# A change to a kernel

A Trainium2 kernel in Tile. Each change is traced through the code before it is run; then its result is given, and at the end why.

## The inputs

From the reference program:

~~~python
D_MODEL = 1024
BATCH = 1
SEQ = 1024
DEPTH = 2
MIX_WIDTH = D_MODEL
A_HEADS = 4
A_HEAD_DIM = MIX_WIDTH // 2 // A_HEADS
A_WIDTH = A_HEADS * A_HEAD_DIM
B_HEADS = 4
B_HEAD_DIM = MIX_WIDTH // 2 // B_HEADS
B_WIDTH = B_HEADS * B_HEAD_DIM
IN_AB = A_WIDTH + 2 * B_WIDTH
CONV_WIDTH = 31
POOL_WINDOWS = (2, 4, 8, 16)
C_GROUPS = len(POOL_WINDOWS)
C_GROUP_DIM = D_MODEL // C_GROUPS
D_FF = int(math.ceil((8 * D_MODEL / 3) / 256) * 256)
N_EVEN = (DEPTH + 1) // 2
N_ODD = DEPTH // 2
RMS_EPS = 1e-6
LN_EPS = 1e-5
kernel_name = "hybrid_fnet_conformer_poolformer_encoder"
_drawn_inputs = setup_inputs
def setup_inputs(seed: int = 0) -> dict:
    key = jax.random.key(seed)
    ks = jax.random.split(key, 20)
    f32 = jnp.float32
    nrm = lambda k, shape, fan_in: jax.random.normal(k, shape, f32) * (fan_in ** -0.5)
    gain = lambda k, shape: 1.0 + 0.05 * jax.random.normal(k, shape, f32)
    return {
        "x": jax.random.normal(ks[0], (BATCH, SEQ, D_MODEL), f32),
        "norm_mix_g": gain(ks[1], (DEPTH, D_MODEL)),
        "norm_ffn_g": gain(ks[2], (DEPTH, D_MODEL)),
        "w_in_ab": nrm(ks[3], (N_EVEN, D_MODEL, IN_AB), D_MODEL),
        "fnet_map": nrm(ks[4], (N_EVEN, A_HEADS, A_HEAD_DIM, A_HEAD_DIM), A_HEAD_DIM),
        "conv_w": nrm(ks[5], (N_EVEN, CONV_WIDTH, B_WIDTH), CONV_WIDTH),
        "conv_b": 0.02 * jax.random.normal(ks[6], (N_EVEN, B_WIDTH), f32),
        "conv_ln_g": gain(ks[7], (N_EVEN, B_WIDTH)),
        "conv_ln_b": 0.02 * jax.random.normal(ks[8], (N_EVEN, B_WIDTH), f32),
        "w_out_ab": nrm(ks[9], (N_EVEN, MIX_WIDTH, D_MODEL), MIX_WIDTH),
        "pool_map": nrm(ks[10], (N_ODD, C_GROUPS, C_GROUP_DIM, C_GROUP_DIM), C_GROUP_DIM),
        "pool_scale": 1.0 + 0.1 * jax.random.normal(ks[11], (N_ODD, D_MODEL), f32),
        "ffn_w_gate": nrm(ks[12], (DEPTH, D_MODEL, D_FF), D_MODEL),
        "ffn_w_up": nrm(ks[13], (DEPTH, D_MODEL, D_FF), D_MODEL),
        "ffn_w_down": nrm(ks[14], (DEPTH, D_FF, D_MODEL), D_FF),
        "final_g": gain(ks[15], (D_MODEL,)),
    }
def setup_inputs(seed=0):
    import zlib
    import numpy as np
    out = dict(_drawn_inputs(seed))
    spreads = {}
    factors = {'conv_b': 3.744, 'conv_ln_b': 7.314}
    for name, (base, spread) in spreads.items():
        noise = np.random.default_rng([zlib.crc32(name.encode()), seed]).standard_normal(out[name].shape)
        drawn = base * np.exp(spread * noise) if base else spread * noise
        out[name] = __import__('jax').numpy.asarray(drawn.astype(out[name].dtype))
    for name, factor in factors.items():
        out[name] = (out[name] * factor).astype(out[name].dtype)
    return out
~~~

## The kernel

This version passes the check below.

~~~python
import math
from contextlib import ExitStack
import numpy as np
import concourse.bass as bass
import concourse.tile as tile
from concourse import mybir
from concourse._compat import with_exitstack
F32 = mybir.dt.float32
F32R = mybir.dt.float32r
AF = mybir.ActivationFunctionType
ALU = mybir.AluOpType
PSUM = bass.MemoryType.PSUM
P = 128
S = 1024
D = 1024
KD = D // P
FF = 2816
NF = FF // P
TH = 512
TAPS = 31
PAD = TAPS // 2
UW = S + 2 * PAD
GROUPS = [4, 4, 4, 4, 4, 2]
WINDOWS = (2, 4, 8, 16)
RMS_EPS = 1e-6
LN_EPS = 1e-5
HALVES = (slice(0, TH), slice(TH, S))
V_MIX, V_FFN, V_FIN, V_CB, V_LG, V_LB, V_PS = 0, 16, 32, 40, 44, 48, 52
NV = 60
@with_exitstack
def trunk(ctx: ExitStack, tc: tile.TileContext, xT, vecs, cw, w_in, w_out, fmap, pmap,
          wg, wu, wd, cen_m, dft_h, dft_l, seq_h, seq_l, out):
    nc = tc.nc
    const = ctx.enter_context(tc.tile_pool(name="const", bufs=1))
    psum = ctx.enter_context(tc.tile_pool(name="psum", bufs=1, space=PSUM))
    arena = ctx.enter_context(tc.tile_pool(name="arena", bufs=1))
    def big(name, dt=F32, shape=(P, 1024)):
        return arena.tile(list(shape), dt, tag="big", name=name, bufs=30)
    def wide(name, cols=UW, dt=F32):
        return arena.tile([P, cols], dt, tag="wide", name=name, bufs=4)
    def half(name, dt=F32):
        return arena.tile([P, TH], dt, tag="half", name=name, bufs=8)
    def small(name, dt=F32):
        return arena.tile([P, TH], dt, tag="ln", name=name, bufs=4)
    def bank(tag="ps"):
        return psum.tile([P, TH], F32, tag=tag, name=tag, bufs=4 if tag == "ps" else 2)
    TT = nc.vector.tensor_tensor
    STT = nc.vector.scalar_tensor_tensor
    vec = const.tile([P, NV], F32, name="vec")
    nc.gpsimd.dma_start(vec, vecs)
    cwt = const.tile([P, 4, TAPS], F32, name="cwt")
    nc.gpsimd.dma_start(cwt, cw)
    ones = const.tile([P, P], F32, name="ones")
    nc.vector.memset(ones, 1.0 / P)
    onesd = const.tile([P, P], F32, name="onesd")
    nc.vector.memset(onesd, 1.0 / D)
    cen = const.tile([P, P], F32, name="cen")
    nc.gpsimd.dma_start(cen, cen_m)
    eps = const.tile([P, 2], F32, name="eps")
    nc.vector.memset(eps[:, 0:1], RMS_EPS)
    nc.vector.memset(eps[:, 1:2], LN_EPS)
    gneg = const.tile([P, NV], F32, name="gneg")
    nc.vector.tensor_scalar(out=gneg, in0=vec, scalar1=-0.5, scalar2=None, op0=ALU.mult)
    def split(hi, lo, src, eng=None):
        nc.scalar.copy(hi, src)
        (eng or nc.vector).tensor_tensor(out=lo, in0=src, in1=hi.bitcast(F32), op=ALU.subtract)
    def mm3(ps, lhs, rhs, start, stop):
        (lh, ll), (rh, rl) = lhs, rhs
        nc.tensor.matmul(ps, lh, rh, start=start, stop=False)
        nc.tensor.matmul(ps, lh, rl, start=False, stop=False)
        nc.tensor.matmul(ps, ll, rh, start=False, stop=stop)
    def load_w(src, cols=1024, eng=None, q=nc.sync):
        raw = arena.tile([P, 1024], F32, tag="raw", name="raw", bufs=2)
        q.dma_start(raw[:, :cols], src)
        wh = arena.tile([P, 1024], F32R, tag="w", name="wh", bufs=6)
        wl = arena.tile([P, 1024], F32R, tag="w", name="wl", bufs=6)
        split(wh[:, :cols], wl[:, :cols], raw[:, :cols], eng)
        return wh, wl
    def wslice(w, i):
        return w[0][:, i * P:(i + 1) * P], w[1][:, i * P:(i + 1) * P]
    def rsqrt2(ps, e, alloc):
        y, v = alloc("y"), alloc("v")
        nc.scalar.activation(y, ps, AF.Abs_reciprocal_sqrt, bias=eps[:, e:e + 1])
        STT(out=v, in0=ps, scalar=(RMS_EPS, LN_EPS)[e], in1=y, op0=ALU.add, op1=ALU.mult)
        TT(out=v, in0=v, in1=y, op=ALU.mult)
        STT(out=v, in0=v, scalar=-3.0, in1=y, op0=ALU.add, op1=ALU.mult)
        return v
    def sq_acc(acc, src, first):
        if first:
            nc.scalar.activation(acc, src, AF.Square)
        else:
            sq = half("sq")
            nc.scalar.activation(sq, src, AF.Square)
            TT(out=acc, in0=acc, in1=sq, op=ALU.add)
    def inv_from(acc):
        ps = bank("lnp")
        nc.tensor.matmul(ps, onesd, acc, start=True, stop=True)
        return rsqrt2(ps, 0, half)
    def inv_rms(xs, t):
        acc = half("acc")
        for k in range(KD):
            sq_acc(acc, xs[k][:, HALVES[t]], k == 0)
        return inv_from(acc)
    gx_h = [big(f"gxh{k}", F32R) for k in range(KD)]
    gx_l = [big(f"gxl{k}", F32R) for k in range(KD)]
    xin = [big(f"xin{k}") for k in range(KD)]
    def load_x(t, eng):
        for k in range(KD):
            eng.dma_start(xin[k][:, HALVES[t]], xT[k][:, HALVES[t]])
        return [xin[k][:, HALVES[t]] for k in range(KD)]
    def split_x(t, xin):
        hs = HALVES[t]
        for k in range(KD):
            g = gneg[:, V_MIX + k:V_MIX + k + 1]
            nc.scalar.activation(gx_h[k][:, hs], xin[k], AF.Copy, scale=g)
            STT(out=gx_l[k][:, hs], in0=xin[k], scalar=g, in1=gx_h[k][:, hs].bitcast(F32),
                op0=ALU.mult, op1=ALU.subtract)
    def acc_x(xin):
        acc = half("acc")
        for k in range(KD):
            sq_acc(acc, xin[k], k == 0)
        return acc
    def in_w(m, q=nc.sync):
        return load_w(w_in[m], q=q)
    def in_mm(w, t):
        ps = bank()
        for k in range(KD):
            mm3(ps, wslice(w, k), (gx_h[k][:, HALVES[t]], gx_l[k][:, HALVES[t]]), k == 0, k == KD - 1)
        return ps
    invs = [None, None]
    us = [wide(f"u{c}") for c in range(4)]
    for u in us:
        nc.gpsimd.memset(u[:, 0:PAD], 0.0)
        nc.gpsimd.memset(u[:, PAD + S:UW], 0.0)
    def vg(c, t, wv, wgt):
        vg_evac(c, t, in_mm(wv, t), in_mm(wgt, t))
    def vg_evac(c, t, pv, pg):
        vt, g = half("vt"), half("g")
        TT(out=vt, in0=pv, in1=invs[t], op=ALU.mult)
        TT(out=g, in0=pg, in1=invs[t], op=ALU.mult)
        nc.scalar.activation(g, g, AF.Sigmoid)
        TT(out=us[c][:, PAD + t * TH:PAD + (t + 1) * TH], in0=vt, in1=g, op=ALU.mult)
    xin0 = load_x(0, nc.sync)
    wv = in_w(4, nc.scalar)
    split_x(0, xin0)
    pv = [in_mm(wv, 0)]
    wgt = in_w(8, nc.scalar)
    xin1 = load_x(1, nc.sync)
    pg = [in_mm(wgt, 0)]
    acc = acc_x(xin0)
    split_x(1, xin1)
    invs[0] = inv_from(acc)
    pv.append(in_mm(wv, 1))
    acc = acc_x(xin1)
    pg.append(in_mm(wgt, 1))
    invs[1] = inv_from(acc)
    for t in range(2):
        vg_evac(0, t, pv[t], pg[t])
    for c in range(1, 4):
        w1 = in_w(4 + c), in_w(8 + c)
        for t in range(2):
            vg(c, t, *w1)
    df_hl = half("df_hl", F32R)
    df_h, df_l = df_hl[:, 0:2 * P], df_hl[:, 2 * P:4 * P]
    nc.gpsimd.dma_start(df_h, dft_h)
    nc.gpsimd.dma_start(df_l, dft_l)
    fm_h, fm_l = load_w(fmap, 512)
    tb_h = [big(f"tbh{i}", F32R, (P, 2, 4, P)) for i in range(2)]
    tb_l = [big(f"tbl{i}", F32R, (P, 2, 4, P)) for i in range(2)]
    for i in range(2):
        ps = bank()
        mm3(ps, (df_h[:, i * P:(i + 1) * P], df_l[:, i * P:(i + 1) * P]),
            (fm_h[:, :512], fm_l[:, :512]), True, True)
        psv = ps.rearrange("p (h e) -> p h e", h=4)
        for hh in range(2):
            pv = psv[:, 2 * hh:2 * hh + 2, :]
            nc.scalar.copy(tb_h[hh][:, :, i, :], pv)
            TT(out=tb_l[hh][:, :, i, :], in0=pv, in1=tb_h[hh][:, :, i, :].bitcast(F32), op=ALU.subtract)
    for dst in tb_h + tb_l:
        nc.vector.tensor_scalar(out=dst[:, :, 2:4, :], in0=dst[:, :, 0:2, :].bitcast(F32),
                                scalar1=-1.0, scalar2=None, op0=ALU.mult)
    sq_h, sq_l = [None] * 4, [None] * 4
    def load_seq(c):
        sq_h[c], sq_l[c] = big(f"sqh{c}", F32R), big(f"sql{c}", F32R)
        nc.gpsimd.dma_start(sq_h[c], seq_h[c])
        nc.gpsimd.dma_start(sq_l[c], seq_l[c])
    load_seq(0)
    load_seq(1)
    z_h, z_l = [], []
    for h in range(4):
        w = in_w(h)
        at = big("at")
        for t in range(2):
            TT(out=at[:, HALVES[t]], in0=in_mm(w, t), in1=invs[t], op=ALU.mult)
        zs = half("zs")
        z_h.append(big("zh", F32R))
        z_l.append(big("zl", F32R))
        q = [at[:, a * 256:(a + 1) * 256] for a in range(4)]
        z0, z1 = zs[:, 0:256], zs[:, 256:512]
        TT(out=z0, in0=q[0], in1=q[2], op=ALU.add)
        TT(out=z1, in0=q[1], in1=q[3], op=ALU.add)
        TT(out=q[0], in0=q[0], in1=q[2], op=ALU.subtract)
        TT(out=q[1], in0=q[1], in1=q[3], op=ALU.subtract)
        TT(out=q[2], in0=z0, in1=z1, op=ALU.add)
        TT(out=q[3], in0=z0, in1=z1, op=ALU.subtract)
        split(z_h[h], z_l[h], at)
    load_seq(2)
    load_seq(3)
    PLAN = ([(2, 1)], [(0, 1), (1, 2)], [(3, 1)], [(0, 1), (1, 0)])
    yb_h = [big(f"ybh{k}", F32R) for k in range(4)] + [None] * 4
    yb_l = [big(f"ybl{k}", F32R) for k in range(4)] + [None] * 4
    for cp in range(2):
        for h in range(4):
            yv_h = yb_h[h].rearrange("p (d c) -> p c d", c=4)
            yv_l = yb_l[h].rearrange("p (d c) -> p c d", c=4)
            wcs = []
            for c in (2 * cp, 2 * cp + 1):
                ps = bank()
                psv = ps.rearrange("p (j n) -> p j n", j=2)
                for j in range(2):
                    n = len(PLAN[c])
                    for i, (zi, tb) in enumerate(PLAN[c]):
                        o = zi * 256 + j * P
                        rhs = tuple(tt[h // 2][:, h % 2, tb:tb + 2, :].rearrange("p a e -> p (a e)")
                                    for tt in (tb_h, tb_l))
                        mm3(psv[:, j, :], (z_h[h][:, o:o + P], z_l[h][:, o:o + P]), rhs, i == 0, i == n - 1)
                wh, wl = half("wch", F32R), half("wcl", F32R)
                nc.scalar.copy(wh, ps)
                TT(out=wl, in0=ps, in1=wh.bitcast(F32), op=ALU.subtract)
                wcs.append((wh, wl))
            ps = bank()
            psv = ps.rearrange("p (c n) -> p c n", c=2)
            for ci, (wh, wl) in enumerate(wcs):
                c = 2 * cp + ci
                n = 0
                for j in range(2):
                    for r in range(2):
                        o = (j * 2 + r) * P
                        g = (r * 2 + j) * 256
                        mm3(psv[:, ci, :], (wh[:, o:o + P], wl[:, o:o + P]),
                            (sq_h[c][:, g:g + 256], sq_l[c][:, g:g + 256]), n == 0, n == 3)
                        n += 1
            nc.scalar.copy(yv_h[:, 2 * cp:2 * cp + 2, :], psv)
            TT(out=yv_l[:, 2 * cp:2 * cp + 2, :], in0=psv,
               in1=yv_h[:, 2 * cp:2 * cp + 2, :].bitcast(F32), op=ALU.subtract)
    xs = [big(f"x{k}") for k in range(KD)]
    for k in range(KD):
        nc.sync.dma_start(xs[k], xT[k])
    def op_one(hf, w, m, t):
        ks = range(4 * hf, 4 * hf + 4)
        ps = bank()
        for k in ks:
            mm3(ps, wslice(w, (k % 4) * 2 + m % 2),
                (yb_h[k][:, HALVES[t]], yb_l[k][:, HALVES[t]]), k == ks[0], k == ks[-1])
        TT(out=xs[m][:, HALVES[t]], in0=ps, in1=xs[m][:, HALVES[t]], op=ALU.add)
    for mp in range(4):
        w = load_w(w_out[mp])
        for m in (2 * mp, 2 * mp + 1):
            for t in range(2):
                op_one(0, w, m, t)
    def conv_dve(c):
        acc = psum.tile([P, S], F32, tag="acc", name="acc", bufs=1)
        cv = []
        for i in range(TAPS - 1):
            wv = cwt[:, c, i:i + 1]
            src = us[c][:, i:i + S]
            if i == 0:
                nc.vector.tensor_scalar(out=acc, in0=src, scalar1=wv,
                                        scalar2=vec[:, V_CB + c:V_CB + c + 1],
                                        op0=ALU.mult, op1=ALU.add)
            else:
                STT(out=acc, in0=src, scalar=wv, in1=acc, op0=ALU.mult, op1=ALU.add)
        for t in range(2):
            cv.append(arena.tile([P, TH], F32, tag="cv", name="cv", bufs=4))
            o = TAPS - 1 + t * TH
            STT(out=cv[t], in0=us[c][:, o:o + TH], scalar=cwt[:, c, TAPS - 1:TAPS],
                in1=acc[:, HALVES[t]], op0=ALU.mult, op1=ALU.add)
        return cv
    def conv_pool(c):
        cv = []
        for t in range(2):
            a = arena.tile([P, TH], F32, tag="cv", name="cv", bufs=4)
            cv.append(a)
            for i in range(TAPS):
                wv = cwt[:, c, i:i + 1]
                src = us[c][:, i + t * TH:i + (t + 1) * TH]
                if i == 0:
                    nc.gpsimd.tensor_scalar(out=a, in0=src, scalar1=wv,
                                            scalar2=vec[:, V_CB + c:V_CB + c + 1],
                                            op0=ALU.mult, op1=ALU.add)
                else:
                    pr = arena.tile([P, TH], F32, tag="pr", name="pr", bufs=2)
                    nc.gpsimd.tensor_scalar(out=pr, in0=src, scalar1=wv, scalar2=None, op0=ALU.mult)
                    nc.gpsimd.tensor_tensor(out=a, in0=a, in1=pr, op=ALU.add)
        return cv
    def conv_ln(c, cv):
        yb_h[4 + c], yb_l[4 + c] = big(f"ybh{4 + c}", F32R), big(f"ybl{4 + c}", F32R)
        for t in range(2):
            hs = HALVES[t]
            ps = bank("lnp")
            nc.tensor.matmul(ps, cen, cv[t], start=True, stop=True)
            sq = small("sq")
            nc.scalar.activation(sq, ps, AF.Square)
            ps2 = bank("lnp")
            nc.tensor.matmul(ps2, ones, sq, start=True, stop=True)
            rs = rsqrt2(ps2, 1, small)
            TT(out=rs, in0=ps, in1=rs, op=ALU.mult)
            sv = small("sv")
            nc.scalar.activation(sv, rs, AF.Silu, bias=vec[:, V_LB + c:V_LB + c + 1],
                                 scale=gneg[:, V_LG + c:V_LG + c + 1])
            split(yb_h[4 + c][:, hs], yb_l[4 + c][:, hs], sv)
    cvs = [conv_pool(0)] + [None] * 3
    for c in range(1, 4):
        cvs[c] = conv_dve(c)
        conv_ln(c, cvs[c])
        if c == 1:
            conv_ln(0, cvs[0])
    for t in range(2):
        for mp in range(4):
            w = load_w(w_out[4 + mp])
            for m in (2 * mp, 2 * mp + 1):
                op_one(1, w, m, t)
    def ffn(layer):
        h_h = [big(f"hh{k}", F32R) for k in range(KD)]
        h_l = [big(f"hl{k}", F32R) for k in range(KD)]
        gcol = V_FFN + 8 * layer
        for t in range(2):
            inv = inv_rms(xs, t)
            for k in range(KD):
                hf = half("hf")
                STT(out=hf, in0=xs[k][:, HALVES[t]], scalar=gneg[:, gcol + k:gcol + k + 1],
                    in1=inv, op0=ALU.mult, op1=ALU.mult)
                split(h_h[k][:, HALVES[t]], h_l[k][:, HALVES[t]], hf)
        acts = {}
        def gate_up(f):
            g_w = load_w(wg[layer, f])
            u_w = load_w(wu[layer, f])
            alloc = wide if f % 4 == 0 else big
            a_h, a_l = alloc("ah", dt=F32R), alloc("al", dt=F32R)
            acts[f] = (a_h, a_l)
            for t in range(2):
                hs = HALVES[t]
                pg, pu = bank(), bank()
                for ps, w in ((pg, g_w), (pu, u_w)):
                    for k in range(KD):
                        mm3(ps, wslice(w, k), (h_h[k][:, hs], h_l[k][:, hs]), k == 0, k == KD - 1)
                s = half("s")
                nc.scalar.activation(s, pg, AF.Silu)
                TT(out=s, in0=pu, in1=s, op=ALU.mult)
                split(a_h[:, hs], a_l[:, hs], s)
        offs = [sum(GROUPS[:i]) for i in range(len(GROUPS))]
        def down(gi):
            gk = GROUPS[gi]
            base = offs[gi] * P * D
            def wload(mp):
                n = P * gk * 256
                src = wd[layer, base + mp * n:base + (mp + 1) * n].rearrange("(p q) -> p q", p=P)
                return load_w(src, gk * 256)
            def one(w, m, t):
                hs = HALVES[t]
                ps = bank()
                for i in range(gk):
                    a_h, a_l = acts[offs[gi] + i]
                    mm3(ps, wslice(w, i * 2 + m % 2), (a_h[:, hs], a_l[:, hs]), i == 0, i == gk - 1)
                TT(out=xs[m][:, hs], in0=ps, in1=xs[m][:, hs], op=ALU.add)
            if gi == len(GROUPS) - 1:
                for t in range(2):
                    for mp in range(4):
                        w = wload(mp)
                        for m in (2 * mp, 2 * mp + 1):
                            one(w, m, t)
            else:
                for mp in range(4):
                    w = wload(mp)
                    for m in (2 * mp, 2 * mp + 1):
                        for t in range(2):
                            one(w, m, t)
        ends = {offs[i] + GROUPS[i] - 1: i for i in range(len(GROUPS))}
        for f in range(NF):
            gate_up(f)
            if f - 1 in ends:
                down(ends[f - 1])
        down(len(GROUPS) - 1)
    ffn(0)
    invs = [inv_rms(xs, t) for t in range(2)]
    M = 8
    HW = S + 2 * M
    for g, w in enumerate(WINDOWS):
        pw = load_w(pmap[g], 512)
        pairs = []
        for kk in range(2):
            k = 2 * g + kk
            hp = wide("hp", HW)
            nc.gpsimd.memset(hp[:, 0:M], 0.0)
            nc.gpsimd.memset(hp[:, M + S:HW], 0.0)
            for t in range(2):
                STT(out=hp[:, M + t * TH:M + (t + 1) * TH], in0=xs[k][:, HALVES[t]],
                    scalar=gneg[:, V_MIX + 8 + k:V_MIX + 8 + k + 1], in1=invs[t],
                    op0=ALU.mult, op1=ALU.mult)
            cur, width, step = hp, HW, 1
            while step < w:
                nxt = wide("pw", HW)
                width -= step
                TT(out=nxt[:, 0:width], in0=cur[:, 0:width], in1=cur[:, step:step + width], op=ALU.add)
                cur, step = nxt, 2 * step
            off = M - w // 2
            d = big("pd")
            hv = hp[:, M:M + S]
            STT(out=d, in0=cur[:, off:off + S], scalar=1.0 / w, in1=hv, op0=ALU.mult, op1=ALU.subtract)
            for pos in list(range(w // 2)) + list(range(S - w // 2 + 1, S)):
                cnt = min(pos + w // 2, S) - max(pos - w // 2, 0)
                STT(out=d[:, pos:pos + 1], in0=cur[:, off + pos:off + pos + 1], scalar=1.0 / cnt,
                    in1=hv[:, pos:pos + 1], op0=ALU.mult, op1=ALU.subtract)
            dh, dl = big("dh", F32R), big("dl", F32R)
            split(dh, dl, d)
            pairs.append((dh, dl))
        for mi in range(2):
            m = 2 * g + mi
            for t in range(2):
                hs = HALVES[t]
                ps = bank()
                for kk in range(2):
                    mm3(ps, wslice(pw, kk * 2 + mi), (pairs[kk][0][:, hs], pairs[kk][1][:, hs]),
                        kk == 0, kk == 1)
                STT(out=xs[m][:, hs], in0=ps, scalar=vec[:, V_PS + m:V_PS + m + 1], in1=xs[m][:, hs],
                    op0=ALU.mult, op1=ALU.add)
    ffn(1)
    for t in range(2):
        hs = HALVES[t]
        inv = inv_rms(xs, t)
        for k in range(KD):
            o = half("o")
            STT(out=o, in0=xs[k][:, hs], scalar=gneg[:, V_FIN + k:V_FIN + k + 1], in1=inv,
                op0=ALU.mult, op1=ALU.mult)
            nc.sync.dma_start(out[k][:, hs], o)
def _round_f32r(a):
    b = np.ascontiguousarray(a, np.float32).view(np.uint32).astype(np.uint64)
    b = (b + 0x7FF + ((b >> 12) & 1)) & 0xFFFFF000
    return b.astype(np.uint32).view(np.float32)
def _pair(a):
    hi = _round_f32r(a.astype(np.float32))
    return hi, (a.astype(np.float32) - hi).astype(np.float32)
def _tables():
    i = np.arange(P)
    ang = 2.0 * np.pi * np.outer(i, i) / P
    norm = 1.0 / math.sqrt(S * P)
    dft = np.concatenate([np.sin(ang), np.cos(ang)], 1)
    b = np.arange(256)
    d = np.arange(256)
    blocks = []
    for c in range(4):
        th = 2.0 * np.pi * ((np.outer(b, 4 * d + c)) % S) / S
        for fn in (np.cos, np.sin):
            m = fn(th) * norm
            for j in range(2):
                blocks.append(m[j * P:(j + 1) * P])
    seq = np.concatenate(blocks, 1).reshape(P, 4, 1024).transpose(1, 0, 2)
    return _pair(dft) + _pair(seq)
def _cols(v):
    return np.ascontiguousarray(v.reshape(-1, P).T)
def kernel(**inputs):
    import concourse.bacc as _bacc
    from concourse.bass_utils import run_bass_kernel_spmd as _run
    f = {k: np.ascontiguousarray(v) for k, v in inputs.items()}
    a = {}
    a["xT"] = np.ascontiguousarray(f["x"][0].T).reshape(KD, P, S)
    a["vecs"] = np.concatenate(
        [_cols(f["norm_mix_g"]), _cols(f["norm_ffn_g"]), _cols(f["final_g"]), _cols(f["conv_b"]),
         _cols(f["conv_ln_g"]), _cols(f["conv_ln_b"]), _cols(f["pool_scale"])], 1)
    a["cw"] = np.ascontiguousarray(f["conv_w"][0].reshape(TAPS, 4, P).transpose(2, 1, 0))
    def tiles(w, mw):
        k, m = w.shape
        return np.ascontiguousarray(
            w.reshape(k // P, P, m // mw, mw).transpose(2, 1, 0, 3)).reshape(m // mw, P, k // P * mw)
    a["w_in"] = tiles(f["w_in_ab"][0], P)
    wo = f["w_out_ab"][0]
    a["w_out"] = np.concatenate([tiles(wo[:512], 256), tiles(wo[512:], 256)], 0)
    a["fmap"] = np.ascontiguousarray(f["fnet_map"][0].transpose(1, 0, 2)).reshape(P, 512)
    a["pmap"] = np.stack([tiles(f["pool_map"][0, g], 256)[0] for g in range(4)])
    a["wg"] = np.stack([tiles(f["ffn_w_gate"][l], P) for l in range(2)])
    a["wu"] = np.stack([tiles(f["ffn_w_up"][l], P) for l in range(2)])
    wd = []
    for l in range(2):
        parts, o = [], 0
        for g in GROUPS:
            parts.append(tiles(f["ffn_w_down"][l, o * P:(o + g) * P], 256).reshape(-1))
            o += g
        wd.append(np.concatenate(parts))
    a["wd"] = np.stack(wd)
    a["cen"] = (np.eye(P) - 1.0 / P).astype(np.float32)
    a["dft_h"], a["dft_l"], a["seq_h"], a["seq_l"] = _tables()
    nc = _bacc.Bacc("TRN2", target_bir_lowering=False, num_devices=1)
    arrays, args = {}, []
    for name, v in a.items():
        v = np.ascontiguousarray(v)
        arrays[f"in_{name}"] = v
        args.append(nc.dram_tensor(f"in_{name}", v.shape, mybir.dt.from_np(v.dtype), kind="ExternalInput").ap())
    args.append(nc.dram_tensor("out_0", (KD, P, S), F32, kind="ExternalOutput").ap())
    with tile.TileContext(nc) as tc:
        trunk(tc, *args)
    r = _run(nc, [arrays], core_ids=[0])
    got = np.asarray(r.results[0]["out_0"]).reshape(D, S)
    return np.ascontiguousarray(got.T).reshape(1, S, D)
~~~

## The check

Each version is built for the chip and then run in the instruction-level simulator with its race detector on. The run must end, and the outputs must be finite and agree with the reference within bounds. A version can fail by a data race, a semaphore race, a deadlock, NaN or inf, wrong values, a read of memory that it has not written, or a refusal by the build. The simulator fills memory that was never written with NaN and refuses most reads of bytes that still belong to an earlier tile. Tile gives a tile its slot at its first write; tiles of one tag take their slots in the order in which the code first writes them, while other ready work may be reordered; a deadlock over slots is found when the kernel is built.

## Change 1, to the kernel above

~~~diff
--- before.py
+++ after.py
@@ -20,7 +20,8 @@
 TAPS = 31
 PAD = TAPS // 2
 UW = S + 2 * PAD
-GROUPS = [4, 4, 4, 4, 4, 2]
+WW = 1056
+GROUPS = [6, 6, 6, 4]
 WINDOWS = (2, 4, 8, 16)
 RMS_EPS = 1e-6
 LN_EPS = 1e-5
@@ -29,17 +30,18 @@
 NV = 60
 @with_exitstack
 def trunk(ctx: ExitStack, tc: tile.TileContext, xT, vecs, cw, w_in, w_out, fmap, pmap,
-          wg, wu, wd, cen_m, dft_h, dft_l, seq_h, seq_l, out):
+          wg, wu, wd, cen_m, pcnt, dft_h, dft_l, seq_h, seq_l, out):
     nc = tc.nc
     const = ctx.enter_context(tc.tile_pool(name="const", bufs=1))
+    dram = ctx.enter_context(tc.tile_pool(name="dram", bufs=1, space=bass.MemoryType.DRAM))
     psum = ctx.enter_context(tc.tile_pool(name="psum", bufs=1, space=PSUM))
     arena = ctx.enter_context(tc.tile_pool(name="arena", bufs=1))
     def big(name, dt=F32, shape=(P, 1024)):
-        return arena.tile(list(shape), dt, tag="big", name=name, bufs=30)
-    def wide(name, cols=UW, dt=F32):
-        return arena.tile([P, cols], dt, tag="wide", name=name, bufs=4)
+        return arena.tile(list(shape), dt, tag="big", name=name, bufs=29)
+    def wide(name, cols=1024, dt=F32):
+        return arena.tile([P, WW], dt, tag="wide", name=name, bufs=4)[:, :cols]
     def half(name, dt=F32):
-        return arena.tile([P, TH], dt, tag="half", name=name, bufs=8)
+        return arena.tile([P, TH], dt, tag="half", name=name, bufs=7)
     def small(name, dt=F32):
         return arena.tile([P, TH], dt, tag="ln", name=name, bufs=4)
     def bank(tag="ps"):
@@ -54,6 +56,9 @@
     nc.vector.memset(ones, 1.0 / P)
     onesd = const.tile([P, P], F32, name="onesd")
     nc.vector.memset(onesd, 1.0 / D)
+    pc = const.tile([P, 4 * 2 * 2 * 8], F32, name="pc")
+    nc.gpsimd.dma_start(pc, pcnt)
+    hsave = const.tile([P, KD, 16], F32, name="hsave")
     cen = const.tile([P, P], F32, name="cen")
     nc.gpsimd.dma_start(cen, cen_m)
     eps = const.tile([P, 2], F32, name="eps")
@@ -64,22 +69,28 @@
     def split(hi, lo, src, eng=None):
         nc.scalar.copy(hi, src)
         (eng or nc.vector).tensor_tensor(out=lo, in0=src, in1=hi.bitcast(F32), op=ALU.subtract)
+    marks = [(0, None)]
+    def paced(ins, rows):
+        mark = next((m for n, m in marks if n >= rows), marks[-1][1])
+        tc.add_manual_dep(ins.ins, mark.ins.name, mybir.DependencyInfo(
+            mybir.DependencyClass.Sync, mybir.DependencyReason.DATA), reason="pace")
     def mm3(ps, lhs, rhs, start, stop):
         (lh, ll), (rh, rl) = lhs, rhs
         nc.tensor.matmul(ps, lh, rh, start=start, stop=False)
         nc.tensor.matmul(ps, lh, rl, start=False, stop=False)
-        nc.tensor.matmul(ps, ll, rh, start=False, stop=stop)
-    def load_w(src, cols=1024, eng=None, q=nc.sync):
+        mm = nc.tensor.matmul(ps, ll, rh, start=False, stop=stop)
+        marks.append((marks[-1][0] + 3 * ps.free_size(), mm))
+    def wtile(name):
+        return arena.tile([P, 1024], F32R, tag="w", name=name, bufs=6)
+    def load_w(src, cols=1024, eng=None, q=nc.sync, alloc=wtile):
         raw = arena.tile([P, 1024], F32, tag="raw", name="raw", bufs=2)
         q.dma_start(raw[:, :cols], src)
-        wh = arena.tile([P, 1024], F32R, tag="w", name="wh", bufs=6)
-        wl = arena.tile([P, 1024], F32R, tag="w", name="wl", bufs=6)
+        wh, wl = alloc("wh"), alloc("wl")
         split(wh[:, :cols], wl[:, :cols], raw[:, :cols], eng)
         return wh, wl
     def wslice(w, i):
         return w[0][:, i * P:(i + 1) * P], w[1][:, i * P:(i + 1) * P]
-    def rsqrt2(ps, e, alloc):
-        y, v = alloc("y"), alloc("v")
+    def rsqrt2(ps, e, y, v):
         nc.scalar.activation(y, ps, AF.Abs_reciprocal_sqrt, bias=eps[:, e:e + 1])
         STT(out=v, in0=ps, scalar=(RMS_EPS, LN_EPS)[e], in1=y, op0=ALU.add, op1=ALU.mult)
         TT(out=v, in0=v, in1=y, op=ALU.mult)
@@ -89,13 +100,13 @@
         if first:
             nc.scalar.activation(acc, src, AF.Square)
         else:
-            sq = half("sq")
+            sq = half("sq")[:, :src.shape[-1]]
             nc.scalar.activation(sq, src, AF.Square)
             TT(out=acc, in0=acc, in1=sq, op=ALU.add)
     def inv_from(acc):
         ps = bank("lnp")
         nc.tensor.matmul(ps, onesd, acc, start=True, stop=True)
-        return rsqrt2(ps, 0, half)
+        return rsqrt2(ps, 0, half("y"), half("v"))
     def inv_rms(xs, t):
         acc = half("acc")
         for k in range(KD):
@@ -128,7 +139,7 @@
             mm3(ps, wslice(w, k), (gx_h[k][:, HALVES[t]], gx_l[k][:, HALVES[t]]), k == 0, k == KD - 1)
         return ps
     invs = [None, None]
-    us = [wide(f"u{c}") for c in range(4)]
+    us = [wide(f"u{c}", UW) for c in range(4)]
     for u in us:
         nc.gpsimd.memset(u[:, 0:PAD], 0.0)
         nc.gpsimd.memset(u[:, PAD + S:UW], 0.0)
@@ -156,6 +167,7 @@
     invs[1] = inv_from(acc)
     for t in range(2):
         vg_evac(0, t, pv[t], pg[t])
+    u0_rows = marks[-1][0]
     for c in range(1, 4):
         w1 = in_w(4 + c), in_w(8 + c)
         for t in range(2):
@@ -258,181 +270,264 @@
         for m in (2 * mp, 2 * mp + 1):
             for t in range(2):
                 op_one(0, w, m, t)
-    def conv_dve(c):
+    def cv_half():
+        return arena.tile([P, TH], F32, tag="cv", name="cv", bufs=6)
+    def tap(c, i, t=None):
+        o, n = (i, S) if t is None else (i + t * TH, TH)
+        return us[c][:, o:o + n], cwt[:, c, i:i + 1]
+    def conv_dve(c, halves, taps, rest=(None, None)):
         acc = psum.tile([P, S], F32, tag="acc", name="acc", bufs=1)
-        cv = []
-        for i in range(TAPS - 1):
-            wv = cwt[:, c, i:i + 1]
-            src = us[c][:, i:i + S]
-            if i == 0:
-                nc.vector.tensor_scalar(out=acc, in0=src, scalar1=wv,
-                                        scalar2=vec[:, V_CB + c:V_CB + c + 1],
-                                        op0=ALU.mult, op1=ALU.add)
-            else:
-                STT(out=acc, in0=src, scalar=wv, in1=acc, op0=ALU.mult, op1=ALU.add)
-        for t in range(2):
-            cv.append(arena.tile([P, TH], F32, tag="cv", name="cv", bufs=4))
-            o = TAPS - 1 + t * TH
-            STT(out=cv[t], in0=us[c][:, o:o + TH], scalar=cwt[:, c, TAPS - 1:TAPS],
-                in1=acc[:, HALVES[t]], op0=ALU.mult, op1=ALU.add)
-        return cv
-    def conv_pool(c):
-        cv = []
-        for t in range(2):
-            a = arena.tile([P, TH], F32, tag="cv", name="cv", bufs=4)
-            cv.append(a)
-            for i in range(TAPS):
-                wv = cwt[:, c, i:i + 1]
-                src = us[c][:, i + t * TH:i + (t + 1) * TH]
+        cv = [cv_half() for _ in range(2)]
+        for t in halves:
+            dst = acc if t is None else acc[:, HALVES[t]]
+            for i in range(taps):
+                src, wv = tap(c, i, t)
                 if i == 0:
-                    nc.gpsimd.tensor_scalar(out=a, in0=src, scalar1=wv,
+                    nc.vector.tensor_scalar(out=dst, in0=src, scalar1=wv,
                                             scalar2=vec[:, V_CB + c:V_CB + c + 1],
                                             op0=ALU.mult, op1=ALU.add)
                 else:
+                    STT(out=dst, in0=src, scalar=wv, in1=dst, op0=ALU.mult, op1=ALU.add)
+            for h in (range(2) if t is None else (t,)):
+                if rest[h] is None:
+                    src, wv = tap(c, taps, h)
+                    STT(out=cv[h], in0=src, scalar=wv, in1=acc[:, HALVES[h]], op0=ALU.mult, op1=ALU.add)
+                else:
+                    TT(out=cv[h], in0=acc[:, HALVES[h]], in1=rest[h], op=ALU.add)
+        return cv
+    def conv_pool(c, taps, rows, step, bias):
+        cv = []
+        for t in range(2):
+            a = cv_half()
+            cv.append(a)
+            for i in taps:
+                src, wv = tap(c, i, t)
+                if i == taps[0]:
+                    ins = nc.scalar.activation(a, src, AF.Identity, scale=wv, bias=bias)
+                else:
                     pr = arena.tile([P, TH], F32, tag="pr", name="pr", bufs=2)
-                    nc.gpsimd.tensor_scalar(out=pr, in0=src, scalar1=wv, scalar2=None, op0=ALU.mult)
+                    ins = nc.scalar.activation(pr, src, AF.Copy, scale=wv)
                     nc.gpsimd.tensor_tensor(out=a, in0=a, in1=pr, op=ALU.add)
-        return cv
+                paced(ins, rows)
+                rows += step
+        return cv, rows
     def conv_ln(c, cv):
         yb_h[4 + c], yb_l[4 + c] = big(f"ybh{4 + c}", F32R), big(f"ybl{4 + c}", F32R)
+        a, b = [small("lna") for _ in range(2)], [small("lnb") for _ in range(2)]
+        for t in range(2):
+            ps = bank("lnp")
+            nc.tensor.matmul(ps, cen, cv[t], start=True, stop=True)
+            nc.scalar.activation(a[t], ps, AF.Square)
+            nc.scalar.copy(cv[t], ps)
+        for t in range(2):
+            ps = bank("lnp")
+            nc.tensor.matmul(ps, ones, a[t], start=True, stop=True)
+            rsqrt2(ps, 1, a[t], b[t])
+            TT(out=b[t], in0=cv[t], in1=b[t], op=ALU.mult)
         for t in range(2):
             hs = HALVES[t]
-            ps = bank("lnp")
-            nc.tensor.matmul(ps, cen, cv[t], start=True, stop=True)
-            sq = small("sq")
-            nc.scalar.activation(sq, ps, AF.Square)
-            ps2 = bank("lnp")
-            nc.tensor.matmul(ps2, ones, sq, start=True, stop=True)
-            rs = rsqrt2(ps2, 1, small)
-            TT(out=rs, in0=ps, in1=rs, op=ALU.mult)
-            sv = small("sv")
-            nc.scalar.activation(sv, rs, AF.Silu, bias=vec[:, V_LB + c:V_LB + c + 1],
+            nc.scalar.activation(a[t], b[t], AF.Silu, bias=vec[:, V_LB + c:V_LB + c + 1],
                                  scale=gneg[:, V_LG + c:V_LG + c + 1])
-            split(yb_h[4 + c][:, hs], yb_l[4 + c][:, hs], sv)
-    cvs = [conv_pool(0)] + [None] * 3
-    for c in range(1, 4):
-        cvs[c] = conv_dve(c)
-        conv_ln(c, cvs[c])
-        if c == 1:
-            conv_ln(0, cvs[0])
-    for t in range(2):
+            split(yb_h[4 + c][:, hs], yb_l[4 + c][:, hs], a[t])
+    DT = 16
+    cv0, rows = conv_pool(0, range(TAPS), u0_rows, 3500, vec[:, V_CB:V_CB + 1])
+    rest3, rows = conv_pool(3, range(DT, TAPS), rows, 4000, 0.0)
+    cv1 = conv_dve(1, (None,), TAPS - 1)
+    conv_ln(1, cv1)
+    conv_ln(0, cv0)
+    cv2 = conv_dve(2, (None,), TAPS - 1)
+    conv_ln(2, cv2)
+    cv3 = conv_dve(3, (0, 1), DT, rest3)
+    conv_ln(3, cv3)
+    turn = [0]
+    def pair():
+        turn[0] += 1
+        i = turn[0] % 4
+        if i == 3:
+            ps = psum.tile([P, 2 * TH], F32, tag="acc", name="acc", bufs=1)
+            return ps[:, :TH], ps[:, TH:]
+        tag = "lnp" if i == 2 else "ps"
+        return bank(tag), bank(tag)
+    def single():
+        turn[0] += 1
+        return bank(("ps", "lnp", "ps")[turn[0] % 3])
+    a_dram = [[dram.tile([P, S], F32, name=f"a{layer}_{f}") for f in range(NF)] for layer in range(2)]
+    def norm(lo, hi):
+        n = hi - lo
+        acc = half("acc")
+        for k in range(KD):
+            sq_acc(acc[:, :n], xs[k][:, lo:hi], k == 0)
+        ps = bank("lnp")[:, :n]
+        nc.tensor.matmul(ps, onesd, acc[:, :n], start=True, stop=True)
+        return rsqrt2(ps, 0, half("y")[:, :n], half("v")[:, :n])
+    def h_make(layer, hs_, t):
+        inv = norm(t * TH, (t + 1) * TH)
+        gcol = V_FFN + 8 * layer
+        for k in range(KD):
+            hf = half("hf")
+            STT(out=hf, in0=xs[k][:, HALVES[t]], scalar=gneg[:, gcol + k:gcol + k + 1],
+                in1=inv, op0=ALU.mult, op1=ALU.mult)
+            split(hs_[0][k][:, HALVES[t]], hs_[1][k][:, HALVES[t]], hf)
+    def gu_w(layer, f, **kw):
+        return load_w(wg[layer, f], **kw), load_w(wu[layer, f], **kw)
+    def gate_up(layer, f, hs_, ws, ts):
+        for t in ts:
+            hs = HALVES[t]
+            banks = pair()
+            for ps, w in zip(banks, ws):
+                for k in range(KD):
+                    mm3(ps, wslice(w, k), (hs_[0][k][:, hs], hs_[1][k][:, hs]), k == 0, k == KD - 1)
+            a = half("s")
+            nc.scalar.activation(a, banks[0], AF.Silu)
+            TT(out=a, in0=banks[1], in1=a, op=ALU.mult)
+            nc.gpsimd.dma_start(a_dram[layer][f][:, hs], a)
+    OFFS = [sum(GROUPS[:i]) for i in range(len(GROUPS))]
+    def load_a(layer, f, alloc):
+        raw = arena.tile([P, 1024], F32, tag="raw", name="raw", bufs=2)
+        nc.sync.dma_start(raw, a_dram[layer][f])
+        ah, al = alloc("ah", dt=F32R), alloc("al", dt=F32R)
+        split(ah, al, raw)
+        return ah, al
+    def wd_src(layer, gi, m):
+        n = P * GROUPS[gi] * P
+        o = OFFS[gi] * P * D + m * n
+        return wd[layer, o:o + n].rearrange("(p q) -> p q", p=P)
+    def down_one(acts, w, m, lo, hi):
+        ps = single()[:, :hi - lo]
+        for i, (ah, al) in enumerate(acts):
+            mm3(ps, wslice(w, i), (ah[:, lo:hi], al[:, lo:hi]), i == 0, i == len(acts) - 1)
+        TT(out=xs[m][:, lo:hi], in0=ps, in1=xs[m][:, lo:hi], op=ALU.add)
+    def down(layer, blocks, after_block):
+        last = len(GROUPS) - 1
+        def alloc_of(gi, i):
+            return wide if layer and gi % 2 == 0 and i < 2 else big
+        acts = [load_a(layer, i, alloc_of(0, i)) for i in range(GROUPS[0])]
+        for gi in range(last):
+            nxt = []
+            for m in range(KD):
+                w = load_w(wd_src(layer, gi, m), GROUPS[gi] * P)
+                for t in range(2):
+                    down_one(acts, w, m, t * TH, (t + 1) * TH)
+                if m >= 1 and len(nxt) < GROUPS[gi + 1]:
+                    i = len(nxt)
+                    nxt.append(load_a(layer, OFFS[gi + 1] + i, alloc_of(gi + 1, i)))
+            acts = nxt
+        n = GROUPS[last] * P
+        ws = []
+        for m in range(KD):
+            both = big("wres", dt=F32R)
+            raw = arena.tile([P, 1024], F32, tag="raw", name="raw", bufs=2)
+            nc.sync.dma_start(raw[:, :n], wd_src(layer, last, m))
+            ws.append((both[:, :n], both[:, n:2 * n]))
+            split(*ws[m], raw[:, :n])
+        for bi, (lo, hi) in enumerate(blocks):
+            for m in range(KD):
+                down_one(acts, ws[m], m, lo, hi)
+            after_block(bi)
+    def h_tiles(n):
+        return [[big(f"h{i}{k}", F32R) if k < n else wide(f"h{i}{k}", dt=F32R) for k in range(KD)]
+                for i in range(2)]
+    def out_b(t):
         for mp in range(4):
-            w = load_w(w_out[4 + mp])
+            w = load_w(w_out[4 + mp], eng=nc.gpsimd)
             for m in (2 * mp, 2 * mp + 1):
                 op_one(1, w, m, t)
-    def ffn(layer):
-        h_h = [big(f"hh{k}", F32R) for k in range(KD)]
-        h_l = [big(f"hl{k}", F32R) for k in range(KD)]
-        gcol = V_FFN + 8 * layer
-        for t in range(2):
-            inv = inv_rms(xs, t)
-            for k in range(KD):
-                hf = half("hf")
-                STT(out=hf, in0=xs[k][:, HALVES[t]], scalar=gneg[:, gcol + k:gcol + k + 1],
-                    in1=inv, op0=ALU.mult, op1=ALU.mult)
-                split(h_h[k][:, HALVES[t]], h_l[k][:, HALVES[t]], hf)
-        acts = {}
-        def gate_up(f):
-            g_w = load_w(wg[layer, f])
-            u_w = load_w(wu[layer, f])
-            alloc = wide if f % 4 == 0 else big
-            a_h, a_l = alloc("ah", dt=F32R), alloc("al", dt=F32R)
-            acts[f] = (a_h, a_l)
-            for t in range(2):
-                hs = HALVES[t]
-                pg, pu = bank(), bank()
-                for ps, w in ((pg, g_w), (pu, u_w)):
-                    for k in range(KD):
-                        mm3(ps, wslice(w, k), (h_h[k][:, hs], h_l[k][:, hs]), k == 0, k == KD - 1)
-                s = half("s")
-                nc.scalar.activation(s, pg, AF.Silu)
-                TT(out=s, in0=pu, in1=s, op=ALU.mult)
-                split(a_h[:, hs], a_l[:, hs], s)
-        offs = [sum(GROUPS[:i]) for i in range(len(GROUPS))]
-        def down(gi):
-            gk = GROUPS[gi]
-            base = offs[gi] * P * D
-            def wload(mp):
-                n = P * gk * 256
-                src = wd[layer, base + mp * n:base + (mp + 1) * n].rearrange("(p q) -> p q", p=P)
-                return load_w(src, gk * 256)
-            def one(w, m, t):
-                hs = HALVES[t]
-                ps = bank()
-                for i in range(gk):
-                    a_h, a_l = acts[offs[gi] + i]
-                    mm3(ps, wslice(w, i * 2 + m % 2), (a_h[:, hs], a_l[:, hs]), i == 0, i == gk - 1)
-                TT(out=xs[m][:, hs], in0=ps, in1=xs[m][:, hs], op=ALU.add)
-            if gi == len(GROUPS) - 1:
-                for t in range(2):
-                    for mp in range(4):
-                        w = wload(mp)
-                        for m in (2 * mp, 2 * mp + 1):
-                            one(w, m, t)
-            else:
-                for mp in range(4):
-                    w = wload(mp)
-                    for m in (2 * mp, 2 * mp + 1):
-                        for t in range(2):
-                            one(w, m, t)
-        ends = {offs[i] + GROUPS[i] - 1: i for i in range(len(GROUPS))}
-        for f in range(NF):
-            gate_up(f)
-            if f - 1 in ends:
-                down(ends[f - 1])
-        down(len(GROUPS) - 1)
-    ffn(0)
-    invs = [inv_rms(xs, t) for t in range(2)]
+    out_b(0)
+    h0 = h_tiles(6)
+    h_make(0, h0, 0)
+    out_b(1)
+    pw = [gu_w(0, f) for f in range(1)]
+    pw.append(gu_w(0, 1, alloc=lambda n: big(n, F32R)))
+    h_make(0, h0, 1)
+    for t in range(2):
+        for f in range(2):
+            gate_up(0, f, h0, pw[f], (t,))
+    for f in range(2, NF):
+        gate_up(0, f, h0, gu_w(0, f), (0, 1))
     M = 8
-    HW = S + 2 * M
-    for g, w in enumerate(WINDOWS):
+    HB = TH + M
+    pcv = pc.rearrange("p (g s c m) -> p g s c m", g=4, s=2, c=2)
+    pinv = {}
+    def pool(t, g, w):
+        hp = wide("hp", 2 * (HB + M)).rearrange("p (c n) -> p c n", c=2)
+        if t == 0:
+            nc.gpsimd.memset(hp[:, :, 0:M], 0.0)
+        else:
+            nc.gpsimd.memset(hp[:, :, HB:HB + M], 0.0)
+            nc.scalar.copy(hp[:, :, 0:2 * M], hsave[:, 2 * g:2 * g + 2, :])
+        for lo, hi in (BLOCKS0[:2] if t == 0 else BLOCKS0[2:]):
+            o = lo + M if t == 0 else lo - (TH - M)
+            for kk in range(2):
+                k = 2 * g + kk
+                STT(out=hp[:, kk, o:o + hi - lo], in0=xs[k][:, lo:hi],
+                    scalar=gneg[:, V_MIX + 8 + k:V_MIX + 8 + k + 1], in1=pinv[lo],
+                    op0=ALU.mult, op1=ALU.mult)
+        if t == 0:
+            nc.scalar.copy(hsave[:, 2 * g:2 * g + 2, :], hp[:, :, TH:TH + 2 * M])
+        cur, width, step = hp, HB + M, 1
+        while step < w:
+            nxt = wide("pw", 2 * (HB + M)).rearrange("p (c n) -> p c n", c=2)
+            width -= step
+            TT(out=nxt[:, :, 0:width], in0=cur[:, :, 0:width], in1=cur[:, :, step:step + width], op=ALU.add)
+            cur, step = nxt, 2 * step
+        off = M - w // 2
+        win, hv = cur[:, :, off:off + TH], hp[:, :, M:M + TH]
+        d = wide("pd", 2 * TH).rearrange("p (c n) -> p c n", c=2)
+        STT(out=d, in0=win, scalar=1.0 / w, in1=hv, op0=ALU.mult, op1=ALU.subtract)
+        e = w // 2 if t == 0 else w // 2 - 1
+        if e:
+            o = 0 if t == 0 else TH - e
+            TT(out=d[:, :, o:o + e], in0=win[:, :, o:o + e], in1=pcv[:, g, t, :, 0:e], op=ALU.mult)
+            TT(out=d[:, :, o:o + e], in0=d[:, :, o:o + e], in1=hv[:, :, o:o + e], op=ALU.subtract)
+        dh, dl = big("dh", F32R, (P, 2, TH)), big("dl", F32R, (P, 2, TH))
+        split(dh, dl, d)
+        return dh, dl
+    def pool_out(t, g, dhl):
         pw = load_w(pmap[g], 512)
-        pairs = []
-        for kk in range(2):
-            k = 2 * g + kk
-            hp = wide("hp", HW)
-            nc.gpsimd.memset(hp[:, 0:M], 0.0)
-            nc.gpsimd.memset(hp[:, M + S:HW], 0.0)
-            for t in range(2):
-                STT(out=hp[:, M + t * TH:M + (t + 1) * TH], in0=xs[k][:, HALVES[t]],
-                    scalar=gneg[:, V_MIX + 8 + k:V_MIX + 8 + k + 1], in1=invs[t],
-                    op0=ALU.mult, op1=ALU.mult)
-            cur, width, step = hp, HW, 1
-            while step < w:
-                nxt = wide("pw", HW)
-                width -= step
-                TT(out=nxt[:, 0:width], in0=cur[:, 0:width], in1=cur[:, step:step + width], op=ALU.add)
-                cur, step = nxt, 2 * step
-            off = M - w // 2
-            d = big("pd")
-            hv = hp[:, M:M + S]
-            STT(out=d, in0=cur[:, off:off + S], scalar=1.0 / w, in1=hv, op0=ALU.mult, op1=ALU.subtract)
-            for pos in list(range(w // 2)) + list(range(S - w // 2 + 1, S)):
-                cnt = min(pos + w // 2, S) - max(pos - w // 2, 0)
-                STT(out=d[:, pos:pos + 1], in0=cur[:, off + pos:off + pos + 1], scalar=1.0 / cnt,
-                    in1=hv[:, pos:pos + 1], op0=ALU.mult, op1=ALU.subtract)
-            dh, dl = big("dh", F32R), big("dl", F32R)
-            split(dh, dl, d)
-            pairs.append((dh, dl))
+        hs = HALVES[t]
         for mi in range(2):
             m = 2 * g + mi
-            for t in range(2):
-                hs = HALVES[t]
-                ps = bank()
-                for kk in range(2):
-                    mm3(ps, wslice(pw, kk * 2 + mi), (pairs[kk][0][:, hs], pairs[kk][1][:, hs]),
-                        kk == 0, kk == 1)
-                STT(out=xs[m][:, hs], in0=ps, scalar=vec[:, V_PS + m:V_PS + m + 1], in1=xs[m][:, hs],
-                    op0=ALU.mult, op1=ALU.add)
-    ffn(1)
-    for t in range(2):
-        hs = HALVES[t]
-        inv = inv_rms(xs, t)
-        for k in range(KD):
-            o = half("o")
-            STT(out=o, in0=xs[k][:, hs], scalar=gneg[:, V_FIN + k:V_FIN + k + 1], in1=inv,
+            ps = single()
+            for kk in range(2):
+                mm3(ps, wslice(pw, kk * 2 + mi), (dhl[0][:, kk, :], dhl[1][:, kk, :]), kk == 0, kk == 1)
+            STT(out=xs[m][:, hs], in0=ps, scalar=vec[:, V_PS + m:V_PS + m + 1], in1=xs[m][:, hs],
+                op0=ALU.mult, op1=ALU.add)
+    BLOCKS0 = [(0, 264), (264, TH + M), (TH + M, S)]
+    h1 = []
+    NP1 = 5
+    def mixer_c(bi):
+        if bi < 2:
+            pinv[BLOCKS0[bi][0]] = norm(*BLOCKS0[bi])
+            return
+        for g, w in enumerate(WINDOWS):
+            pool_out(0, g, pool(0, g, w))
+        h1.extend(h_tiles(8))
+        h_make(1, h1, 0)
+        ws = gu_w(1, 0)
+        pinv[BLOCKS0[2][0]] = norm(*BLOCKS0[2])
+        for f in range(NP1):
+            gate_up(1, f, h1, ws, (0,))
+            if f + 1 < NP1:
+                ws = gu_w(1, f + 1)
+            if f < 4:
+                pool_out(1, f, pool(1, f, WINDOWS[f]))
+            if f == 3:
+                h_make(1, h1, 1)
+    down(0, BLOCKS0, mixer_c)
+    for f in range(NP1):
+        gate_up(1, f, h1, gu_w(1, f), (1,))
+    for f in range(NP1, NF):
+        gate_up(1, f, h1, gu_w(1, f), (0, 1))
+    BLOCKS1 = [(0, TH), (TH, TH + 256), (TH + 256, S)]
+    def final(bi):
+        lo, hi = BLOCKS1[bi]
+        inv = norm(lo, hi)
+        for k in range(KD):
+            o = half("o")[:, :hi - lo]
+            STT(out=o, in0=xs[k][:, lo:hi], scalar=gneg[:, V_FIN + k:V_FIN + k + 1], in1=inv,
                 op0=ALU.mult, op1=ALU.mult)
-            nc.sync.dma_start(out[k][:, hs], o)
+            (nc.sync if k % 2 else nc.scalar).dma_start(out[k][:, lo:hi], o)
+    down(1, BLOCKS1, final)
 def _round_f32r(a):
     b = np.ascontiguousarray(a, np.float32).view(np.uint32).astype(np.uint64)
     b = (b + 0x7FF + ((b >> 12) & 1)) & 0xFFFFF000
@@ -483,11 +578,18 @@
     for l in range(2):
         parts, o = [], 0
         for g in GROUPS:
-            parts.append(tiles(f["ffn_w_down"][l, o * P:(o + g) * P], 256).reshape(-1))
+            parts.append(tiles(f["ffn_w_down"][l, o * P:(o + g) * P], P).reshape(-1))
             o += g
         wd.append(np.concatenate(parts))
     a["wd"] = np.stack(wd)
     a["cen"] = (np.eye(P) - 1.0 / P).astype(np.float32)
+    pcnt = np.zeros((4, 2, 2, 8), np.float32)
+    for g, w in enumerate(WINDOWS):
+        for e in range(w // 2):
+            pcnt[g, 0, :, e] = 1.0 / (e + w // 2)
+        for e in range(w // 2 - 1):
+            pcnt[g, 1, :, e] = 1.0 / (w - 1 - e)
+    a["pcnt"] = np.broadcast_to(pcnt.reshape(1, -1), (P, 128))
     a["dft_h"], a["dft_l"], a["seq_h"], a["seq_l"] = _tables()
     nc = _bacc.Bacc("TRN2", target_bir_lowering=False, num_devices=1)
     arrays, args = {}, []
~~~

### Trace

1. The diff, in order.
- Constants: `WW = 1056`, `GROUPS = [6, 6, 6, 4]`.
- Signature and pools: `pcnt` is added, with a DRAM pool. Tag `big` goes 30 to 29 and `half` 8 to 7; `wide` keeps 4 slots, each [P,1056] and sliced.
- Constants in SBUF: `pc` (128 columns) and `hsave` (8x16).
- `marks`/`paced`: manual dependencies on earlier matmuls.
- `load_w` takes an allocator; `rsqrt2` takes its tiles.
- Convolution: `conv_dve`, `conv_pool` (ScalarE product, GpSimd add), `conv_ln` in place; `cv` has 6 slots.
- PSUM: `pair` rotates over `ps`, `lnp`, `acc`, and `single` over `ps`, `lnp`.
- FFN: activations spill to `a_dram` and return through `load_a`, tags `raw` and `big`/`wide`; `down` is rewritten with prefetch into `nxt`.
- Pool mixer in halves with `hsave`; final norm in blocks; host tiling of `wd` at width 128 and the `pcnt` table.

2. SBUF space. In bytes per partition: `big` 29x4096 = 118784, `wide` 4x4224 = 16896, `half` 7x2048 = 14336, `ln` 8192, `cv` 6x2048 = 12288, `pr` 4096, `raw` 8192, `w` 24576. These sum to 207360. Constants at 32-byte rounding: 256+512+512+512+512+32+256+512+512 = 3616. Total 210976, under about 208 KiB. The old total, by the same sum, was 212000, so the footprint falls. PSUM: `ps` 4, `lnp` 2, `acc` 2 banks, which is 8.

3. Can `paced` make a cycle? `mark = next((m for n, m in marks if n >= rows), marks[-1][1])` picks only a matmul already traced. `u0_rows` is positive, so the `(0, None)` entry is never chosen. Every edge points backwards in the trace, and the matmuls before it do not need the `cv` tiles.

4. Convolution. Channel 0: first tap by Identity with bias, then 30 products on `pr` (2 slots) added on GpSimd, all in SBUF, legal for GpSimd. Channel 3: taps 16 to 30 in `rest3` with bias 0.0, taps 0 to 15 in `acc` with the bias, joined by `TT(out=cv[h], in0=acc[:, HALVES[h]], in1=rest[h], op=ALU.add)`. Channels 1 and 2: taps 0 to 29, then tap 30 by the `rest[h] is None` branch. Slots of `cv`: 2+2+2 = 6 for cv0, rest3, cv1; cv2 waits on the pair that `conv_ln` releases. All 31 taps are covered once.

5. `conv_ln` reuses `a[t]` as square, as y and as Silu output; each overwrite follows a read that Tile tracks. Four `ln` slots are exactly a0, a1, b0, b1. Sign: `rsqrt2` gives -2/sqrt and `gneg` carries -0.5, product positive. No fault.

6. `big` around the spectral part. gx 16, tb 4, sq 4 is 24; at head 2, z of two heads 4 and `at` 1 give 29, so `z_h[2]` must wait. What frees slots? The last reader of gx is `in_mm(w, t)` of head 3, which needs two `ps` banks and two `w` slots but no new `big` tile. It can run, and 16 slots come free.

7. `h_make(0, h0, 0)` before `out_b(1)`: live are x 8 and yb4 to yb7 in pairs 8; h0 adds 12 in `big`, giving 28, and 4 in `wide` after the `us` tiles end. The second pair of `pw` wants 4 more, obtained after `out_b(1)` releases yb. The first pair's `w` tiles come after those of `out_b(1)`. Closed.

8. `gate_up` writes both halves of each `a_dram` tile before `load_a` reads it whole; for layer 1 the first five f do t=0 inside `mixer_c` and t=1 after `down(0)`. No unwritten DRAM byte is read.

9. `down(0, ...)`: can `big` hold a group and the next one? The allocator is `return wide if layer and gi % 2 == 0 and i < 2 else big`. With `layer` 0 it always gives `big`. Live at gi = 0: xs 8, which persist, and acts 6x2 = 12, total 20. The spare is 9. h0 has ended, since all gate_up calls come before.

10. Prefetch by hand, gi = 0: `if m >= 1 and len(nxt) < GROUPS[gi + 1]` loads a0 at m=1, a1 at m=2, a2 at m=3, a3 at m=4, a4 at m=5, a5 at m=6. a0 to a3 take 8 slots, total 28. a4's `ah` takes slot 29. a4's `al` has none. Every acts tile is read by `down_one` up to m=7, so none is released before the m=7 matmuls.

11. Does m=7 depend on the blocked tile? Tag `raw` has 2 slots, shared by `load_w` and `load_a`, first written in code order: w(5), a4, w(6), a5, w(7).
- a4's raw is held, because its subtraction into `al` cannot run.
- w(6) uses the other slot; its split goes to tag `w`, so it is released.
- a5's raw then takes that slot by DMA. Its `ah` must wait behind a4's `al`, so it is held.
- w(7) finds no `raw` slot.
The m=7 matmuls wait for w(7); the acts release waits for those matmuls; a4's `al` waits for that release. The circle closes.

12. Could reordering escape it? a5's raw precedes w(7) within its tag whatever other work moves, and xs slots never end before the final output. Layer 1 by contrast puts four act tiles in `wide`: 8+8+12 = 28, which fits. Layer 0 needs 8+12+12 = 32 against 29. Group 1 to group 2 in layer 0 would meet the same count.

13. The rest, briefly. Pool tables: `pcnt` counts e+w/2 at the left and w-1-e at the right, matching the old `cnt`. `hsave` is written at t=0 before its t=1 read. `wd` tiling at 128 matches `wslice(w, i)`. Nothing there comes earlier than the slot cycle.

14. Forecast: the slot circle among `big`, `raw` and the m=7 matmuls of `down(0)` holds on every schedule and would be found when the kernel is built, ahead of any numeric outcome.

Verdict before the run: it deadlocks (chance of passing: 5 in 100).

### Result

The version deadlocked.

~~~text
DeadlockException: Deadlock detected!
Tile al_5708 (needed by I-5710, InstTensorTensor from kernel.py::71) is waiting for a slot of tag 'big' of pool 'arena' (bufs=29); all of that tag's slots are held by ah_5371, ah_5377, ah_5383, ah_5389, ah_5395, ah_5401, ah_5499, ah_5551, ah_5603, ah_5655, ah_5707, al_5372, al_5378, al_5384, al_5390, al_5396, al_5402, al_5500, al_5552, al_5604, al_5656, x0_1503, x1_1504, x2_1505, x3_1506, x4_1507, x5_1508, x6_1509, x7_1510.
Tile raw_5763 (needed by I-5764, InstDMACopy from kernel.py::87) is waiting for a slot of tag 'raw' (without tag= or offset=, a tile's tag is its name) of pool 'arena' (bufs=2); all of that tag's slots are held by raw_5705, raw_5757.
If the tiles on a line above must be live at the same time, raise bufs= for their tag or give some of them another tag.
  line 601, in kernel: with tile.TileContext(nc) as tc:
~~~

## Trying a fix

Step 10's count is the message's first line: `al_5708` is a4's `al`, and the 29 holders are `x0` to `x7`, eleven `ah` and ten `al`. `raw_5763` is w(7) of step 11, held out by `raw_5705` and `raw_5757`. Layer 0 needs the `wide` slots too.

~~~diff
--- before.py
+++ after.py
@@ -401,5 +401,5 @@
         last = len(GROUPS) - 1
         def alloc_of(gi, i):
-            return wide if layer and gi % 2 == 0 and i < 2 else big
+            return wide if gi % 2 == 0 and i < 2 else big
         acts = [load_a(layer, i, alloc_of(0, i)) for i in range(GROUPS[0])]
         for gi in range(last):
~~~

Groups 0 and 2 put four tiles each in `wide`, so layer 0 peaks at 8+8+12 = 28 of 29 `big` slots, with no added space. The `h0` tiles in `wide` end before `down(0)`, group 0 ends before group 2 loads, and group 2 ends before `pool` takes `hp`. The later mixer peaks near 8+16+4 = 28. The remaining risk is a race or wrong value in code that the build never reached. Chance of passing: 83 in 100.

The patched version passed the check.

The run confirms that the build finds no slot cycle and that the check's numbers and races hold; the patched version was not run on a chip. The patch cures the fault and keeps the prefetch and `GROUPS`. It uses the idle `wide` slots of layer 0: there group 0 now waits for the last readers of the `h0` tiles, group 2 for those of group 0, and the first `hp` for those of group 2. Stopping the layer 0 prefetch at four activations, eight tiles, until the m=7 matmuls are issued would be another place; that was not run.

## Why change 1 failed

The deciding rule is Tile's stated one: a tile gets its slot at its first write, and tiles of one tag are first written in code order. A prefetched tile that finds no slot beside the present group may wait for that group's last matmul, as long as nothing that the matmul needs is queued behind it. Here the two blocked prefetches held both `raw` slots, and w(7), which the last matmuls need, had to come after them.

Before the change, `down` ran one `gate_up` late, and `alloc = wide if f % 4 == 0 else big` kept that next pair out of `big`. Activations also never passed through `raw`.

On a chip. The build stops while the instructions are being ordered, so no program exists and nothing reaches a chip.

The trace in hindsight. The forecast was right. Steps 9 to 11 decided it, and the message bears them out. The second shortage of step 12, group 1 to group 2 in layer 0, is absent from the patched version, which needs 28 there, as it does from group 0 to group 1. The failing build left the numeric checks of steps 4, 5 and 13 open; the patched version, where those lines stand unchanged, passed them.

To carry over. When a change prefetches a next group of tiles while the present group is still being read, add up per tag the persistent tiles plus both groups for each layer and allocator branch, then see whether a blocked tile holds a staging slot that the release depends on.
